# A change to a kernel

A Trainium2 kernel in raw Bass. Each change is traced through the code before it is run; then its result is given, and at the end why.

## The inputs

From the reference program:

~~~python
D_MODEL = 1024
BATCH = 1
SEQ = 2048
DEPTH = 1
HEAD_DIM = 64
MIX_WIDTH = D_MODEL
A_WIDTH = MIX_WIDTH // 4
A_HEADS = A_WIDTH // HEAD_DIM
CHUNK = 128
B_WIDTH = MIX_WIDTH // 2
B_HEADS = B_WIDTH // HEAD_DIM
B_KV_HEADS = B_HEADS // 4
KV_WIDTH = B_KV_HEADS * HEAD_DIM
WINDOW = 128
BLOCK = WINDOW
N_BUCKETS = 32
MAX_DISTANCE = 128
C_WIDTH = MIX_WIDTH - A_WIDTH - B_WIDTH
CONV_WIDTH = 31
IN_WIDTH = 2 * A_WIDTH + B_WIDTH + 2 * KV_WIDTH + 2 * C_WIDTH
N_EXPERTS = 32
N_GROUPS = 4
EXPERTS_PER_GROUP = N_EXPERTS // N_GROUPS
TOP_K = 2
D_EXPERT = D_MODEL // 2
MOE_BLOCK = 128
ALPHA = (2 * DEPTH) ** 0.25
BETA = (8 * DEPTH) ** -0.25
LN_EPS = 1e-5
ADA_SCALE = 0.2
NEG_INF = -1e30
kernel_name = 'hybrid_gmlp_swa_conformer_grouped_moe_encoder'
_drawn_inputs = setup_inputs
def setup_inputs(seed: int = 0) -> dict:
    key = jax.random.key(seed)
    ks = iter(jax.random.split(key, 40))
    def nrm(shape, s=1.0):
        return s * jax.random.normal(next(ks), shape, jnp.float32)
    L = DEPTH
    return {
        'x': nrm((BATCH, SEQ, D_MODEL)),
        'c': nrm((BATCH, D_MODEL)),
        'ada_w': nrm((L, D_MODEL, 6 * D_MODEL), ADA_SCALE * D_MODEL ** -0.5),
        'ada_b': nrm((L, 6 * D_MODEL), 0.02),
        'w_in': nrm((L, D_MODEL, IN_WIDTH), D_MODEL ** -0.5),
        'b_in': nrm((L, IN_WIDTH), 0.02),
        'gmlp_ln_g': 1.0 + nrm((L, A_WIDTH), 0.02),
        'gmlp_ln_b': nrm((L, A_WIDTH), 0.02),
        'gmlp_ws': nrm((L, A_HEADS, CHUNK, CHUNK), CHUNK ** -0.5),
        'gmlp_bs': 1.0 + nrm((L, A_HEADS, CHUNK), 0.02),
        'attn_sink': nrm((L, B_HEADS), 0.5),
        'conv_w': nrm((L, CONV_WIDTH, C_WIDTH), CONV_WIDTH ** -0.5),
        'conv_b': nrm((L, C_WIDTH), 0.02),
        'conv_ln_g': 1.0 + nrm((L, C_WIDTH), 0.02),
        'conv_ln_b': nrm((L, C_WIDTH), 0.02),
        'w_out': nrm((L, MIX_WIDTH, D_MODEL), BETA * MIX_WIDTH ** -0.5),
        'b_out': nrm((L, D_MODEL), 0.02),
        'ln_mix_g': 1.0 + nrm((L, D_MODEL), 0.02),
        'ln_mix_b': nrm((L, D_MODEL), 0.02),
        'w_gate': nrm((L, N_EXPERTS, D_MODEL, D_EXPERT), D_MODEL ** -0.5),
        'w_up': nrm((L, N_EXPERTS, D_MODEL, D_EXPERT), D_MODEL ** -0.5),
        'w_down': nrm((L, N_EXPERTS, D_EXPERT, D_MODEL), BETA * D_EXPERT ** -0.5),
        'ln_ffn_g': 1.0 + nrm((L, D_MODEL), 0.02),
        'ln_ffn_b': nrm((L, D_MODEL), 0.02),
        'rel_bias': nrm((N_BUCKETS, B_HEADS), 0.5),
        'router_w': nrm((D_MODEL, N_EXPERTS), D_MODEL ** -0.5),
        'router_bias': nrm((N_EXPERTS,), 0.01),
    }
def setup_inputs(seed=0):
    import zlib
    import numpy as np
    out = dict(_drawn_inputs(seed))
    spreads = {}
    factors = {'gmlp_ln_g': 3.631,
     'gmlp_ln_b': 4.599,
     'gmlp_bs': 3.406,
     'attn_sink': 8.0,
     'conv_ln_g': 3.731,
     'conv_ln_b': 6.593,
     'ln_ffn_g': 2.827,
     'ln_ffn_b': 2.91}
    for name, (base, spread) in spreads.items():
        noise = np.random.default_rng([zlib.crc32(name.encode()), seed]).standard_normal(out[name].shape)
        drawn = base * np.exp(spread * noise) if base else spread * noise
        out[name] = __import__('jax').numpy.asarray(drawn.astype(out[name].dtype))
    for name, factor in factors.items():
        out[name] = (out[name] * factor).astype(out[name].dtype)
    return out
~~~

## The kernel

This version passes the check below. Parts that the changes do not touch are left out, as marked.

~~~python
import math
from contextlib import ExitStack
import numpy as np
import concourse.bass as bass
from concourse import mybir
ALU = mybir.AluOpType
ACT = mybir.ActivationFunctionType
AX = mybir.AxisListType
F32 = mybir.dt.float32
F32R = mybir.dt.float32r
I32 = mybir.dt.int32
P = 128
D = 1024
SEQ = 2048
TILES = SEQ // P
DC = D // P
# ... lines 17 to 20 left out
HALO = TAPS // 2
# ... lines 22 to 31 left out
DE = D // 2
EC = DE // P
# ... lines 34 to 36 left out
HALF = 512
BLOCKS_MAX = 64
PIECE = 2
TABLE_ROWS = 6
SETS = 4
# ... lines 42 to 107 left out
def row_of(ap, t):
    return ap[bass.ds(t, 1)].rearrange("a p n -> (a p) n")
GATE, VALUE, SGU_V, SGU_U, KEY, VAL, QUERY = range(7)
# ... lines 111 to 118 left out
EDGE = 32
SPAN = SEQ // 2
CONV_FIRST = (0, SPAN - EDGE // 2)
# ... lines 122 to 139 left out
def project_tokens(nc, io, keep):
    with ExitStack() as ctx:
        def sb(name, shape, dt=F32):
            return ctx.enter_context(nc.sbuf_tensor(name, shape, dt))
# ... lines 144 to 151 left out
        x_hi = [sb(f"x_hi_{m}", [P, DC, HALF], F32R) for m in range(2)]
# ... lines 153 to 241 left out
        def y_source(h, c, tap):
            first = EDGE + CONV_FIRST[h] - SPAN * h - HALO + tap
            return y_win[:, c, first:first + CONV_COUNT[h]]
# ... lines 245 to 249 left out
        def _(sp):
# ... lines 251 to 343 left out
            for slot in range(2):
                sp.wait_ge(cat_stored[slot], 16 * N_STAGED)
                sp.wait_ge(q_stored[slot], 16 * units_up_to(UNITS - 1, (QUERY,)))
# ... lines 347 to 349 left out
        def _(pe):
            mm, tr = nc.tensor.matmul, nc.tensor.transpose
            pe.wait_ge(consts_landed, 16 * 5)
            mm(banks[4][0:B_HEADS, :], relb[:, :], onehot, start=True, stop=True).then_inc(toe_filled, 1)
            pe.wait_ge(params_landed, 16 * N_PARAMS)
            for c in range(2):
                for hh in range(2):
                    rows, head = slice(HD * hh, HD * hh + HD), 2 * c + hh
                    out = banks[5][rows, c * P:(c + 1) * P]
                    mm(out, g_shift[:, head * HD:(head + 1) * HD], g_ws[:, head, :], start=True, stop=False)
                    last = mm(out, ident[:, 0:1].to_broadcast([P, HD]), g_bs[:, head, :], start=False, stop=True)
            last.then_inc(bias_filled, 1)
            pe.wait_ge(ada_used, DC)
            for at in range(2 * DC):
                last = mm(banks[6][:, at:at + 1], ada_sum[at // DC][:, (at % DC) * P:(at % DC + 1) * P],
                          C["ones"][:, 0:1], start=True, stop=True)
            last.then_inc(ada_summed, 1)
            def project(n):
# ... lines 368 to 375 left out
                for k in range(DC):
                    if p == 0 and side == 0:
                        pe.wait_ge(x_low, DC * macro + k + 1)
                    mm(bank[:, :], w_hi[side][:, k, :], x_hi[m][:, k, :], start=(k == 0), stop=False)
                    mm(bank[:, :], w_hi[side][:, k, :], x_lo[m][:, k, :], start=False, stop=False)
                    last = mm(bank[:, :], w_lo[side][:, k, :], x_hi[m][:, k, :], start=False, stop=(k == DC - 1))
                last.then_inc(filled, 1)
            def sum_late(i):
# ... lines 384 to 389 left out
                for q in range(4):
                    last = mm(banks[ADA_BANK][32 * q:32 * q + 32, :], ada_silu[:, k:k + 1].to_broadcast([P, 32]),
# ... lines 392 to 407 left out
            def mix(macro):
# ... lines 409 to 414 left out
                for c in range(2):
                    for i in range(4):
                        for hh in range(2):
                            head = 2 * c + hh
                            last = mm(banks[MIX_BANKS[c]][HD * hh:HD * hh + HD, i * P:(i + 1) * P],
# ... lines 420 to 429 left out
            def conv_mean(h):
# ... lines 431 to 437 left out
                for w in range(len(LN_WINDOWS[h])):
                    n = LN_WINDOWS[h][w][1]
                    for c in range(CC):
                        last = mm(banks[LN_BANKS[w]][:, 0:n], C["mean_c"], conv[:, c, conv_cols(h, w)],
                                  start=(c == 0), stop=(c == CC - 1))
                    last.then_inc(mean_filled, 1)
            def conv_var(h):
                for w in range(len(LN_WINDOWS[h])):
                    n = LN_WINDOWS[h][w][1]
                    pe.wait_ge(sq_ready, windows_before(h, w) + 1)
                    for c in range(CC):
                        last = mm(banks[LN_BANKS[w]][:, 0:n], C["mean_c"], y_win[:, c, conv_cols(h, w)],
# ... lines 450 to 472 left out
        def _(dve):
            tt, ts, stt, copy = (nc.vector.tensor_tensor, nc.vector.tensor_scalar, nc.vector.scalar_tensor_tensor,
# ... lines 475 to 479 left out
            def low(out, raw, high):
                return tt(out, raw, high, ALU.subtract)
# ... lines 482 to 503 left out
            def split_w(h, p, side):
                c = chunk_of(h, p, side)
                dve.wait_ge(w_high, c + 1)
                low(w_lo[side][:, :, :], w_raw[side][:, :, :], w_hi[side][:, :, :].bitcast(F32)).then_inc(w_low, 1)
# ... lines 508 to 511 left out
            def split_x(macro, k):
                dve.wait_ge(x_high, DC * macro + k + 1)
                low(x_lo[macro % 2][:, k, :], x_raw[:, k, :], x_hi[macro % 2][:, k, :].bitcast(F32)
# ... lines 515 to 524 left out
            copy(g_bias[:, :, :].rearrange("p a b -> p (a b)"), banks[5][:, 0:2 * P]).then_inc(bias_ready, 1)
# ... lines 526 to 567 left out
            def gate_sgu(macro):
# ... lines 569 to 580 left out
                for c in range(2):
                    index = ya_index(macro, c)
                    dve.wait_ge(cat_high, index + 1)
                    low(cat_stage[:, index % 2, 1, :].bitcast(F32R), gelu_u[:, c, :], cat_stage[:, index % 2, 0, :]
# ... lines 585 to 601 left out
            def split_yc(h):
                for w in range(len(LN_WINDOWS[h])):
                    n = LN_WINDOWS[h][w][1]
                    for c in range(CC):
                        index = yc_index(h, w, c)
                        dve.wait_ge(cat_high, index + 1)
                        low(cat_stage[:, index % 2, 1, 0:n].bitcast(F32R), conv[:, c, conv_cols(h, w)],
                            cat_stage[:, index % 2, 0, 0:n]).then_inc(cat_low, 1)
            for h in range(2):
                taps = convolve(h)
                for r in range(PER_HALF):
# ... lines 613 to 617 left out
                    if kind == VALUE:
                        if h == 1 and p == 0 and m == 0:
                            dve.wait_ge(var_filled, len(LN_WINDOWS[0]))
                            copy(y_win[:, :, 0:EDGE], y_win[:, :, SPAN:SPAN + EDGE]).then_inc(dve_steps, steps.one())
# ... lines 622 to 632 left out
                    elif kind == QUERY:
                        dve.wait_ge(kq_high, units_up_to(n, (KEY, QUERY)))
                        slot = (units_up_to(n, (QUERY,)) - 1) % 2
                        stt(q_stage[:, slot, 1, :].bitcast(F32R), bank[:, :], bias, q_stage[:, slot, 0, :], ALU.add,
                            ALU.subtract).then_inc(dve_emptied, 1)
                    if WO_AT <= n < WO_AT + 2 * WO_ROWS:
                        k, low_part = divmod(n - WO_AT, 2)
                        if low_part:
                            dve.wait_ge(wo_high, k + 1)
                            stage = wo_stage[k % 2]
                            low(stage.bitcast(F32R), stage, wo_stage_hi).then_inc(wo_low, 1)
# ... lines 644 to 689 left out
        def _(act):
# ... lines 691 to 702 left out
            def split_w(h, p, side):
# ... lines 704 to 707 left out
                nc.scalar.copy(w_hi[side][:, :, :], w_raw[side][:, :, :]).then_inc(w_high, 1)
# ... lines 709 to 712 left out
            def split_x(macro, k):
                nc.scalar.copy(x_hi[macro % 2][:, k, :], x_raw[:, k, :]).then_inc(x_high, 1)
# ... lines 715 to 728 left out
            def keep_val(macro):
                act.wait_ge(val_filled, macro + 1)
                nc.scalar.copy(v_all[:, 4 * macro:4 * macro + 4, :].rearrange("p a b -> p (a b)"),
                               banks[VAL_BANK][:, :]).then_inc(val_emptied, 1)
            def high_ya(macro):
                for c in range(2):
# ... lines 735 to 738 left out
                    nc.scalar.copy(cat_stage[:, index % 2, 0, :].bitcast(F32R), gelu_u[:, c, :]).then_inc(cat_high, 1)
# ... lines 740 to 748 left out
            def silu(h):
                for w in range(len(LN_WINDOWS[h])):
# ... lines 751 to 758 left out
                    for c in range(CC):
                        index = yc_index(h, w, c)
                        act.wait_ge(cat_stored[index % 2], 32 * (index // 2))
                        nc.scalar.copy(cat_stage[:, index % 2, 0, 0:n].bitcast(F32R), conv[:, c, cols]
                                       ).then_inc(cat_high, 1)
            for n in range(UNITS):
# ... lines 765 to 804 left out
                if WO_AT <= n < WO_AT + 2 * WO_ROWS and (n - WO_AT) % 2 == 0:
# ... lines 806 to 809 left out
                    nc.scalar.copy(wo_stage_hi.bitcast(F32R), wo_stage[k % 2]).then_inc(wo_high, 1)
# ... lines 811 to 868 left out
def attend_tokens(nc, io, keep):
    with ExitStack() as ctx:
        def sb(name, shape, dt=F32):
            return ctx.enter_context(nc.sbuf_tensor(name, shape, dt))
        def sem(name):
            return ctx.enter_context(nc.semaphore(name))
# ... lines 875 to 951 left out
        def band_cols(t):
            first = max(t - 1, 0) - (t - 1)
            return slice(P * first, P * (first + len(blocks_of_tile(t))))
        block = ctx.enter_context(nc.Block())
        @block.sync
        def _(sp):
# ... lines 958 to 974 left out
            sp.dma_start(band_bias[:, :, :], bass.AP(io["toe"], 0, [[4 * P - 1, P], [4 * P * P, B_HEADS], [1, BAND]])
# ... lines 976 to 1005 left out
        def _(pe):
            mm, tr = nc.tensor.matmul, nc.tensor.transpose
# ... lines 1008 to 1018 left out
            def scores(t, i):
# ... lines 1020 to 1025 left out
                for at, (ql, kl) in enumerate(((0, 0), (0, 1), (1, 0))):
                    for g in range(KV_HEADS):
                        rows = slice(HD * g, HD * g + HD)
                        last = mm(S[g][:, 0:n], q[rows, t % 2, i, ql, :], k_all[rows, kl, keys],
# ... lines 1030 to 1038 left out
            def project(t, i):
                if i == 0:
# ... lines 1041 to 1047 left out
                    for half in range(2):
                        cols = slice(half * HALF, (half + 1) * HALF)
                        mm(W[half][:, :], ones_r[:, :], out_bias[:, cols], start=True, stop=False)
                for k in (2 * i, 2 * i + 1):
                    if t == 0:
                        pe.wait_ge(wo_landed[k], 16)
                    for half in range(2):
                        cols = slice(half * HALF, (half + 1) * HALF)
                        mm(W[half][:, :], cat_chunk(t, k, 0), wo[:, k, 0, cols], start=False, stop=False)
                        mm(W[half][:, :], cat_chunk(t, k, 0), wo[:, k, 1, cols], start=False, stop=False)
                        last = mm(W[half][:, :], cat_chunk(t, k, 1), wo[:, k, 0, cols], start=False,
# ... lines 1059 to 1061 left out
            def weigh(t):
# ... lines 1063 to 1066 left out
                for c, b in enumerate(blocks_of_tile(t)):
                    for g in range(KV_HEADS):
                        rows = slice(HD * g, HD * g + HD)
                        last = mm(O[rows, :], v_all[:, b, rows],
# ... lines 1071 to 1082 left out
            def logits(t):
# ... lines 1084 to 1090 left out
                for k in range(DC):
                    last = mm(M[:, 0:E], h2T[:, k, :], rw[:, k, :], start=(k == 0), stop=(k == DC - 1))
                last.then_inc(logits_filled, 1)
            def positions(u):
# ... lines 1095 to 1098 left out
                for i in range(2):
                    out = M[:, P + i * E:P + (i + 1) * E]
                    mm(out, C["earlier"], mask[:, i, :], start=True, stop=False)
                    last = mm(out, C["ones"], carry[:, :], start=False, stop=(i == 0))
                last = mm(out, C["ones"], mask[:, 0, :], start=False, stop=True)
# ... lines 1104 to 1122 left out
        def _(dve):
            tt, ts, stt, copy = (nc.vector.tensor_tensor, nc.vector.tensor_scalar, nc.vector.scalar_tensor_tensor,
# ... lines 1125 to 1127 left out
            def low(out, raw, high):
                return tt(out, raw, high, ALU.subtract)
            nc.vector.memset(out_bias[:, :].bitcast(F32), 0.0).then_inc(bias_cleared, 1)
            copy(ones_r[:, :], C["ones"]).then_inc(ones_ready, 1)
# ... lines 1132 to 1180 left out
            def low_yb(t):
                dve.wait_ge(yb_high, t + 1)
                low(yb[:, t % 2, :, 1, :], O[:, :].rearrange("p (a b) -> p a b", a=QPAIRS),
# ... lines 1184 to 1202 left out
            def place(u):
# ... lines 1204 to 1229 left out
                copy(keep["routes"][:, 2 * u:2 * u + 2, :], route[:, :, :]).then_inc(route_kept, 1)
# ... lines 1231 to 1359 left out
        def _(act):
            af = nc.scalar.activation
            def keep_probs(t, i):
                n = len(blocks_of_tile(t))
                for g in range(KV_HEADS):
# ... lines 1365 to 1367 left out
                    nc.scalar.copy(pT[:, g, 0:n, i, :], T[g][:, 0:n * P].rearrange("p (a b) -> p a b", b=P)
# ... lines 1369 to 1386 left out
            for s in range(STEPS):
# ... lines 1388 to 1397 left out
                if route_of is not None:
                    for part in range(2):
# ... lines 1400 to 1402 left out
                        nc.scalar.copy(h2T[:, 4 * part:4 * part + 4, :], T[part][:, :].rearrange(
                            "p (a b) -> p a b", a=4)).then_inc(h2T_ready, 1)
                if attn is not None:
# ... lines 1406 to 1408 left out
                    nc.scalar.copy(yb[:, attn % 2, :, 0, :], O[:, :].rearrange("p (a b) -> p a b", a=QPAIRS)
# ... lines 1410 to 1415 left out
                        act.wait_ge(x1_steps, out)
                        act.wait_ge(h2_ready, out)
                    af(xn[:, :], r[:, :], ACT.Identity, bias=r_stat[:, 16:17], scale=r_stat[:, 15:16]
                       ).then_inc(xn_ready, 1)
                if route_of is not None:
                    act.wait_ge(logits_filled, route_of + 1)
                    if route_of >= 4:
                        act.wait_ge(sc_read, route_of // 2 - 1)
                    af(sc[:, route_of // 2 % 2, route_of % 2, :], M[:, 0:E], ACT.Sigmoid).then_inc(sc_ready, 1)
        @block.gpsimd
        def _(pool):
            ps = nc.gpsimd
            nc.clear_and_free_semaphores(keep["done_semaphores"])
            for s in range(STEPS):
                out = tile_at(s, 2)
                if out is not None:
                    pool.wait_ge(eps_ready, out + 1)
                    if out > 0:
                        pool.wait_ge(xn_ready, out)
                    ps.tensor_tensor(r_stat[:, 15:16], r_stat[:, 14:15], C["minus_half"], ALU.pow
                                     ).then_inc(rstd_ready, 1)
                if (u := pair_at(s, 7)) is not None:
                    if u > 0:
                        pool.wait_ge(ids_scattered, 64 * u)
                    ps.tensor_copy(token[:, :], C["token_tiles"][:, 2 * u:2 * u + 2]).then_inc(token_ready, 1)
                    pool.wait_ge(token_ready, u + 1)
                    pool.wait_ge(addr_ready, u + 1)
                    for i in range(2):
                        for choice in range(2):
                            pool.indirect_dma_start(
                                io["list"], bass.IndirectOffsetOnAxis(addr[:, i, choice:choice + 1], 0),
                                token[:, i:i + 1], None).then_inc(ids_scattered, 16)
            pool.wait_ge(ids_scattered, 32 * TILES)
def run_experts(nc, io, keep):
    with ExitStack() as ctx:
        def sb(name, shape, dt=F32):
            return ctx.enter_context(nc.sbuf_tensor(name, shape, dt))
        def sem(name):
            return ctx.enter_context(nc.semaphore(name))
        const = keep["const"]
        C = {k: const[:, a:b] for k, (a, b) in CONST.items()}
        ident = C["identity"]
        NJ = BLOCKS_MAX + 2
        gu_raw = sb("gate_up_raw", [P, 2, DC, 2 * DE])
        down_raw = sb("down_raw", [P, EC, D])
        gu_hi, gu_lo = sb("gate_up_hi", [P, DC, 2 * DE], F32R), sb("gate_up_lo", [P, DC, 2 * DE], F32R)
        down_hi, down_lo = sb("down_hi", [P, EC, D], F32R), sb("down_lo", [P, EC, D], F32R)
        x_rows = sb("x_rows", [P, D])
        x_hi, x_lo = sb("x_hi", [P, DC, P], F32R), sb("x_lo", [P, DC, P], F32R)
        gate_silu, hidden = sb("gate_silu", [P, DE]), sb("hidden", [P, DE])
        h_hi, h_lo = sb("h_hi", [P, EC, P], F32R), sb("h_lo", [P, EC, P], F32R)
        y_rows = sb("y_rows", [P, D])
        lists = sb("lists", [P, LIST_COLS], I32)
        row_index = sb("row_index", [P, 1], I32)
        zeros = sb("zeros", [P, P])
        counts, n_blocks = sb("counts", [E, 1]), sb("n_blocks", [E, 1])
        over = sb("over", [E, TILES - 1])
        block_end, first_block, blocks_of = sb("block_end", [P, E]), sb("first_block", [P, E]), sb("blocks_of", [P, E])
        ended, passed = sb("ended", [P, E]), sb("passed", [P, E])
        row_of_tile = sb("row_of_tile", [P, TILES])
        of_block = sb("of_block", [P, TABLE_ROWS + 3])
        table = sb("table", [1, TABLE_ROWS, NJ], I32)
        G, U = (ctx.enter_context(nc.psum_tensor(n, [P, DE], F32)) for n in ("psum_gate", "psum_up"))
        X = [ctx.enter_context(nc.psum_tensor(f"psum_x{i}", [P, HALF], F32)) for i in range(2)]
        Y = [ctx.enter_context(nc.psum_tensor(f"psum_y{i}", [P, HALF], F32)) for i in range(2)]
        H = ctx.enter_context(nc.psum_tensor("psum_h", [P, HALF], F32))
        N = ctx.enter_context(nc.psum_tensor("psum_counts", [P, HALF], F32))
        lists_landed, counted, table_steps, table_ready = (
            sem("lists_landed"), sem("counted"), sem("table_steps"), sem("table_ready"))
        n_blocks_ready, of_block_ready = sem("n_blocks_ready"), sem("of_block_ready")
        rows_steps, unused_cleared = sem("rows_steps"), sem("unused_cleared")
        gu_landed = [sem(f"gate_up_landed_{piece}") for piece in range(DC // PIECE)]
        down_landed = [sem(f"down_landed_{piece}") for piece in range(EC // PIECE)]
        gu_high_ready, gu_low_ready = sem("gu_high_ready"), sem("gu_low_ready")
        down_high_ready, down_low_ready = sem("down_high_ready"), sem("down_low_ready")
        index_ready, x_gathered = sem("index_ready"), sem("x_gathered")
        x_transposed, x_high_ready, x_low_ready = sem("x_transposed"), sem("x_high_ready"), sem("x_low_ready")
        gu_chunk_done, silu_ready, hidden_ready = sem("gu_chunk_done"), sem("silu_ready"), sem("hidden_ready")
        h_transposed, h_high_ready, h_low_ready = sem("h_transposed"), sem("h_high_ready"), sem("h_low_ready")
        down_chunk_done, y_emptied, y_stored = sem("down_chunk_done"), sem("y_emptied"), sem("y_stored")
        def table_value(engine, row, j, low, high):
            return engine.value_load(table[0:1, row, bass.ds(j, 1)], min_val=low, max_val=high)
        def raw_chunk(slot, k):
            return gu_raw[:, bass.ds(slot, 1), k, :].rearrange("p a b -> p (a b)")
        def blocks(engine, but=0):
            return table_value(engine, 3, but, E - but, BLOCKS_MAX - but)
        block = ctx.enter_context(nc.Block())
        @block.sync
        def _(sp):
            sp.dma_start(lists[:, :], io["list_rows"]).then_inc(lists_landed, 16)
            def load(raw, source, chunks, e, landed, low_ready, back):
                for piece in range(chunks // PIECE):
                    src = row_of(source, (chunks // PIECE) * e + piece)
                    waits = []
                    if not isinstance(e, int) or e > 0:
                        waits.append((landed[piece], 16 * e))
                    if not isinstance(e, int) or e >= back:
                        waits.append((low_ready, chunks * e + PIECE * (piece + 1) - back * chunks))
                    wait_apart(sp, (lists_landed, 16), *waits)
                    sp.dma_start(raw[:, PIECE * piece:PIECE * (piece + 1), :].rearrange("p a b -> p (a b)"), src
                                 ).then_inc(landed[piece], 16)
            def load_gate_up(e, slot):
                load(gu_raw[:, slot], io["w_gate_up"], DC, e, gu_landed, gu_low_ready, 2)
            def load_down(e):
                load(down_raw, io["w_down"], EC, e, down_landed, down_low_ready, 1)
            load_gate_up(0, 0)
            load_gate_up(1, 1)
            load_down(0)
            with sp.Fori(1, E // 2) as pair:
                for slot in range(2):
                    load_gate_up(2 * pair + slot, slot)
                    load_down(2 * pair + (slot - 1))
            load_down(E - 1)
            sp.wait_ge(table_ready, 1)
            n_unused = table_value(sp, 4, 0, 0, BLOCKS_MAX - E)
            with sp.Fori(0, n_unused) as i:
                sp.dma_start(io["y_rows"][bass.ds((BLOCKS_MAX - 1 - i) * P, P), :].rearrange("p (a b) -> p a b", b=P),
                             zeros[:, :].unsqueeze(1).to_broadcast([P, DC, P])).then_inc(unused_cleared, 16)
            sp.sem_inc(unused_cleared, 16)
            wait_apart(sp, (table_ready, 1), (unused_cleared, 16 * n_unused + 16))
        @block.gpsimd
        def _(pool):
            pool.wait_ge(lists_landed, 16)
            def gather(j):
                column = 0
                if not isinstance(j, int) or j > 0:
                    column = table_value(pool, 1, j, 0, LIST_COLS - 1)
                    wait_apart(pool, (table_ready, 1), (x_transposed, j))
                nc.gpsimd.tensor_copy(row_index[:, :], lists[:, bass.ds(column, 1)]).then_inc(index_ready, 1)
                wait_apart(pool, (table_ready, 1), (index_ready, j + 1))
                pool.indirect_dma_start(x_rows[:, :], None, io["h2_rows"],
                                        bass.IndirectOffsetOnAxis(row_index[:, 0:1], 0)).then_inc(x_gathered, 16)
            gather(0)
            pool.wait_ge(table_ready, 1)
            n = blocks(pool)
            with pool.Fori(1, n + 1) as j:
                gather(j)
        @block.tensor
        def _(pe):
            mm, tr = nc.tensor.matmul, nc.tensor.transpose
            mm(N[0:E, 0:1], keep["carry"][:, :], C["ones"][:, 0:1], start=True, stop=True).then_inc(counted, 1)
            pe.wait_ge(n_blocks_ready, 1)
            for i in range(2):
                last = mm(N[:, (i + 1) * E:(i + 2) * E], n_blocks[:, 0:1].to_broadcast([E, P]),
                          C["earlier"][0:E, 1 - i:E + 1 - i], start=True, stop=True)
            last.then_inc(counted, 1)
            pe.wait_ge(of_block_ready, 1)
            for row in range(TABLE_ROWS):
                last = mm(H[0:1, row * NJ:(row + 1) * NJ], of_block[:, row:row + 1], ident[:, 0:NJ],
                          start=True, stop=True)
            last.then_inc(counted, 1)
            def transpose_x(j):
                pe.wait_ge(x_gathered, 16 * (j + 1))
                for k in range(DC):
                    last = tr(X[k // 4][:, (k % 4) * P:(k % 4 + 1) * P], x_rows[:, k * P:(k + 1) * P], ident)
                last.then_inc(x_transposed, 1)
            def gate_up(j, e):
                pe.wait_ge(x_low_ready, j + 1)
                if not isinstance(j, int) or j > 0:
                    pe.wait_ge(hidden_ready, j)
                for k in range(DC):
                    pe.wait_ge(gu_low_ready, DC * e + (k + 1))
                    first, final = k == 0, k == DC - 1
                    gate, up = slice(0, DE), slice(DE, 2 * DE)
                    mm(G[:, :], x_hi[:, k, :], gu_hi[:, k, gate], start=first, stop=False)
                    mm(G[:, :], x_hi[:, k, :], gu_lo[:, k, gate], start=False, stop=False)
                    mm(U[:, :], x_hi[:, k, :], gu_hi[:, k, up], start=first, stop=False)
                    mm(U[:, :], x_hi[:, k, :], gu_lo[:, k, up], start=False, stop=False)
                    mm(G[:, :], x_lo[:, k, :], gu_hi[:, k, gate], start=False, stop=final)
                    mm(U[:, :], x_lo[:, k, :], gu_hi[:, k, up], start=False, stop=final).then_inc(gu_chunk_done, 1)
            def down(j, e):
                pe.wait_ge(h_low_ready, j + 1)
                pe.wait_ge(y_emptied, j + 1)
                for c in range(EC):
                    pe.wait_ge(down_low_ready, EC * e + (c + 1))
                    for half in range(2):
                        cols = slice(half * HALF, (half + 1) * HALF)
                        mm(Y[half][:, :], h_hi[:, c, :], down_hi[:, c, cols], start=(c == 0), stop=False)
                        mm(Y[half][:, :], h_hi[:, c, :], down_lo[:, c, cols], start=False, stop=False)
                    for half in range(2):
                        cols = slice(half * HALF, (half + 1) * HALF)
                        last = mm(Y[half][:, :], h_lo[:, c, :], down_hi[:, c, cols], start=False,
                                  stop=(c == EC - 1))
                    last.then_inc(down_chunk_done, 1)
            def transpose_hidden(j):
                pe.wait_ge(hidden_ready, j + 1)
                if not isinstance(j, int) or j > 0:
                    pe.wait_ge(h_low_ready, j)
                for c in range(EC):
                    last = tr(H[:, c * P:(c + 1) * P], hidden[:, c * P:(c + 1) * P], ident)
                last.then_inc(h_transposed, 1)
            transpose_x(0)
            gate_up(0, 0)
            pe.wait_ge(table_ready, 1)
            transpose_x(1)
            following = table_value(pe, 0, 1, 0, E - 1)
            transpose_hidden(0)
            gate_up(1, following)
            last_block = blocks(pe, but=1)
            with pe.Fori(1, last_block) as j:
                before = table_value(pe, 0, j - 1, 0, E - 1)
                transpose_x(j + 1)
                down(j - 1, before)
                following = table_value(pe, 0, j + 1, 0, E - 1)
                transpose_hidden(j)
                gate_up(j + 1, following)
            last_but_one = blocks(pe, but=2)
            before = table_value(pe, 0, last_but_one, 0, E - 1)
            transpose_x(last_block + 1)
            down(last_but_one, before)
            transpose_hidden(last_block)
            down(last_block, E - 1)
        @block.scalar
        def _(act):
            af = nc.scalar.activation
            def split_gate_up(e, slot, j):
                for k in range(DC):
                    if k % PIECE == 0:
                        act.wait_ge(gu_landed[k // PIECE], 16 * (e + 1))
                    if j is not None:
                        act.wait_ge(gu_chunk_done, DC * j + (k + 1))
                    nc.scalar.copy(gu_hi[:, k, :], raw_chunk(slot, k)).then_inc(gu_high_ready, 1)
            def split_down(e, j):
                for c in range(EC):
                    if c % PIECE == 0:
                        act.wait_ge(down_landed[c // PIECE], 16 * (e + 1))
                    if j is not None:
                        act.wait_ge(down_chunk_done, EC * j + (c + 1))
                    nc.scalar.copy(down_hi[:, c, :], down_raw[:, c, :]).then_inc(down_high_ready, 1)
            def split_x(j):
                act.wait_ge(x_transposed, j + 1)
                for i in range(2):
                    last = nc.scalar.copy(x_hi[:, 4 * i:4 * i + 4, :].rearrange("p a b -> p (a b)"), X[i][:, :])
                last.then_inc(x_high_ready, 1)
            def silu(j):
                act.wait_ge(gu_chunk_done, DC * (j + 1))
                af(gate_silu[:, :], G[:, :], ACT.Silu).then_inc(silu_ready, 1)
            def split_hidden(j):
                act.wait_ge(h_transposed, j + 1)
                nc.scalar.copy(h_hi[:, :, :].rearrange("p a b -> p (a b)"), H[:, :]).then_inc(h_high_ready, 1)
            def store_y(j):
                act.wait_ge(down_chunk_done, EC * (j + 1))
                act.wait_ge(y_stored, 16 * (j + 1))
                for half in range(2):
                    last = nc.scalar.copy(y_rows[:, half * HALF:(half + 1) * HALF], Y[half][:, :])
                last.then_inc(y_emptied, 1)
                act.wait_ge(y_emptied, j + 2)
                act.dma_start(io["y_rows"][bass.ds(j * P, P), :], y_rows[:, :]).then_inc(y_stored, 16)
            act.sem_inc(y_emptied, 1)
            act.sem_inc(y_stored, 16)
            split_gate_up(0, 0, None)
            act.wait_ge(table_ready, 1)
            split_x(0)
            n = blocks(act)
            next_first = table_value(act, 2, 1, 0, 1)
            after_next_first = table_value(act, 2, 2, 0, 1)
            silu(0)
            split_x(1)
            split_hidden(0)
            with act.If(next_first > 0):
                split_gate_up(table_value(act, 0, 1, 0, E - 1), table_value(act, 5, 1, 0, 1), 0)
            split_down(0, None)
            with act.If(after_next_first > 0):
                split_gate_up(table_value(act, 0, 2, 0, E - 1), table_value(act, 5, 2, 0, 1), 1)
            with act.Fori(1, n) as j:
                silu(j)
                split_x(j + 1)
                is_first = table_value(act, 2, j, 0, 1)
                with act.If(is_first > 0):
                    split_down(table_value(act, 0, j, 0, E - 1), j - 1)
                store_y(j - 1)
                next_first = table_value(act, 2, j + 2, 0, 1)
                expert, slot = table_value(act, 0, j + 2, 0, E - 1), table_value(act, 5, j + 2, 0, 1)
                split_hidden(j)
                with act.If(next_first > 0):
                    split_gate_up(expert, slot, j + 1)
            store_y(n - 1)
            wait_apart(act, (table_ready, 1), (y_stored, 16 * (n + 1)))
        @block.vector
        def _(dve):
            tt, ts, stt, copy = (nc.vector.tensor_tensor, nc.vector.tensor_scalar, nc.vector.scalar_tensor_tensor,
                                 nc.vector.tensor_copy)
            reduce, ttr = nc.vector.tensor_reduce, nc.vector.tensor_tensor_reduce
            made = Count()
            made.begin(0)
            def after():
                dve.wait_ge(table_steps, made.now())
            dve.wait_ge(counted, 1)
            copy(counts[:, :], N[0:E, 0:1]).then_inc(table_steps, made.one())
            after()
            ts(over[:, :], C["tile_starts"][0:E, :], counts[:, 0:1], None, ALU.is_lt).then_inc(table_steps, made.one())
            after()
            reduce(n_blocks[:, :], over[:, :], AX.X, ALU.add).then_inc(table_steps, made.one())
            after()
            ts(n_blocks[:, :], n_blocks[:, :], 1.0, None, ALU.add).then_inc(n_blocks_ready, 1)
            nc.vector.memset(zeros[:, :], 0.0).then_inc(table_steps, made.one())
            dve.wait_ge(counted, 2)
            copy(block_end[:, :], N[:, E:2 * E]).then_inc(table_steps, made.one())
            copy(first_block[:, :], N[:, 2 * E:3 * E]).then_inc(table_steps, made.one())
            after()
            tt(blocks_of[:, :], block_end[:, :], first_block[:, :], ALU.subtract).then_inc(table_steps, made.one())
            number = C["token_tiles"][:, 0:1]
            ts(ended[:, :], block_end[:, :], number, None, ALU.is_le).then_inc(table_steps, made.one())
            after()
            expert, column, is_first, n_all, n_fewer, odd, n_ended, n_passed, live = (
                of_block[:, i:i + 1] for i in range(TABLE_ROWS + 3))
            reduce(n_ended, ended[:, :], AX.X, ALU.add).then_inc(table_steps, made.one())
            ttr(passed[:, :], ended[:, :], blocks_of[:, :], 1.0, 0.0, ALU.mult, ALU.add, n_passed
                ).then_inc(table_steps, made.one())
            after()
            ttr(passed[:, :], ended[:, :], C["alternating"], 1.0, 0.0, ALU.mult, ALU.add, odd
                ).then_inc(table_steps, made.one())
            ts(expert, n_ended, float(E - 1), None, ALU.min).then_inc(table_steps, made.one())
            ts(live, n_ended, E - 0.5, None, ALU.is_lt).then_inc(table_steps, made.one())
            tt(n_passed, number, n_passed, ALU.subtract).then_inc(table_steps, made.one())
            tt(n_all, block_end[:, E - 1:E], number, ALU.subtract).then_inc(table_steps, made.one())
            ts(n_fewer, block_end[:, E - 1:E], -1.0, float(BLOCKS_MAX), ALU.mult, ALU.add
               ).then_inc(table_steps, made.one())
            after()
            ts(is_first, n_passed, 0.5, None, ALU.is_lt).then_inc(table_steps, made.one())
            tt(n_passed, n_passed, live, ALU.mult).then_inc(table_steps, made.one())
            after()
            tt(is_first, is_first, live, ALU.mult).then_inc(table_steps, made.one())
            stt(column, expert, float(TILES), n_passed, ALU.mult, ALU.add).then_inc(table_steps, made.one())
            after()
            tt(live, live, live, ALU.mult).then_inc(of_block_ready, 1)
            dve.wait_ge(counted, 3)
            copy(table[:, :, :].rearrange("p a b -> p (a b)"), H[0:1, 0:TABLE_ROWS * NJ]).then_inc(table_ready, 1)
            def low(out, raw, high):
                return tt(out, raw, high.bitcast(F32), ALU.subtract)
            def split_gate_up(e, slot):
                for k in range(DC):
                    dve.wait_ge(gu_high_ready, DC * e + (k + 1))
                    low(gu_lo[:, k, :], raw_chunk(slot, k), gu_hi[:, k, :]).then_inc(gu_low_ready, 1)
            def split_down(e):
                for c in range(EC):
                    dve.wait_ge(down_high_ready, EC * e + (c + 1))
                    low(down_lo[:, c, :], down_raw[:, c, :], down_hi[:, c, :]).then_inc(down_low_ready, 1)
            def split_x(j):
                dve.wait_ge(x_high_ready, j + 1)
                for i in range(2):
                    last = low(x_lo[:, 4 * i:4 * i + 4, :].rearrange("p a b -> p (a b)"), X[i][:, :],
                               x_hi[:, 4 * i:4 * i + 4, :].rearrange("p a b -> p (a b)"))
                last.then_inc(x_low_ready, 1)
            def hide(j):
                dve.wait_ge(silu_ready, j + 1)
                tt(hidden[:, :], gate_silu[:, :], U[:, :], ALU.mult).then_inc(hidden_ready, 1)
            def split_hidden(j):
                dve.wait_ge(h_high_ready, j + 1)
                low(h_lo[:, :, :].rearrange("p a b -> p (a b)"), H[:, :],
                    h_hi[:, :, :].rearrange("p a b -> p (a b)")).then_inc(h_low_ready, 1)
            split_gate_up(0, 0)
            split_x(0)
            dve.wait_ge(table_ready, 1)
            n = blocks(dve)
            next_first = table_value(dve, 2, 1, 0, 1)
            after_next_first = table_value(dve, 2, 2, 0, 1)
            hide(0)
            split_x(1)
            split_hidden(0)
            with dve.If(next_first > 0):
                split_gate_up(table_value(dve, 0, 1, 0, E - 1), table_value(dve, 5, 1, 0, 1))
            split_down(0)
            with dve.If(after_next_first > 0):
                split_gate_up(table_value(dve, 0, 2, 0, E - 1), table_value(dve, 5, 2, 0, 1))
            with dve.Fori(1, n) as j:
                hide(j)
                split_x(j + 1)
                is_first = table_value(dve, 2, j, 0, 1)
                with dve.If(is_first > 0):
                    split_down(table_value(dve, 0, j, 0, E - 1))
                next_first = table_value(dve, 2, j + 2, 0, 1)
                expert, slot = table_value(dve, 0, j + 2, 0, E - 1), table_value(dve, 5, j + 2, 0, 1)
                split_hidden(j)
                with dve.If(next_first > 0):
                    split_gate_up(expert, slot)
            routes = keep["routes"]
            rows = Count()
            rows.begin(0)
            def after_rows():
                dve.wait_ge(rows_steps, rows.now())
            dve.wait_ge(hidden_ready, n)
            one_hot = gate_silu[:, 0:TILES * E].rearrange("p (t e) -> p t e", e=E)
            for choice in range(2):
                e_of, place = routes[:, :, 3 * choice], routes[:, :, 3 * choice + 1]
                tt(one_hot, C["e_plus_1"].unsqueeze(1).to_broadcast([P, TILES, E]),
                   e_of.unsqueeze(2).to_broadcast([P, TILES, E]), ALU.subtract).then_inc(rows_steps, rows.one())
                after_rows()
                ts(gate_silu[:, 0:TILES * E], gate_silu[:, 0:TILES * E], 1.0, None, ALU.is_equal
                   ).then_inc(rows_steps, rows.one())
                after_rows()
                tt(one_hot, one_hot, first_block[:, :].unsqueeze(1).to_broadcast([P, TILES, E]), ALU.mult
                   ).then_inc(rows_steps, rows.one())
                after_rows()
                reduce(row_of_tile[:, :], one_hot, AX.X, ALU.add).then_inc(rows_steps, rows.one())
                after_rows()
                stt(keep["y_index"][:, :, choice], row_of_tile[:, :], float(P), place, ALU.mult, ALU.add
                    ).then_inc(rows_steps, rows.one())
def combine(nc, io, keep):
    with ExitStack() as ctx:
        def sb(name, shape, dt=F32):
            return ctx.enter_context(nc.sbuf_tensor(name, shape, dt))
        def sem(name):
            return ctx.enter_context(nc.semaphore(name))
        minus_half = keep["const"][:, CONST["minus_half"][0]:CONST["minus_half"][1]]
        out_gain, out_shift = sb("out_gain", [P, D]), sb("out_shift", [P, D])
        gain2 = sb("gain2", [P, D])
        y_a, y_b, x1 = (sb(n, [P, SETS, D]) for n in ("y_a", "y_b", "x1_again"))
        index = sb("index", [P, SETS, 2], I32)
        gate = sb("gate", [P, SETS, 2])
        stat = sb("stat", [P, SETS, 20])
        rows_landed = sem("out_rows_landed")
        gathered, x1_moved = ([sem(f"{name}_{b}") for b in range(SETS)] for name in ("gathered", "x1_moved"))
        index_ready, weighed, steps, var_ready, rstd_ready, out_ready = (
            sem(name) for name in ("y_index_ready", "weighed", "out_norm_steps", "var_ready", "rstd_ready", "out_ready"))
        centred, scaled = sem("centred"), sem("scaled")
        block = ctx.enter_context(nc.Block())
        def tiles(engine, body):
            for b in range(SETS):
                body(0, b)
            with engine.Fori(1, TILES // SETS) as i:
# ... lines 1837 to 1870 left out
        def _(pool):
            ps = nc.gpsimd
            pool.wait_ge(rows_landed, 48)
            def fetch(i, b):
                t = SETS * i + b
                ps.tensor_copy(index[:, b, :], keep["y_index"][:, bass.ds(t, 1), :].rearrange("p a b -> p (a b)")
                               ).then_inc(index_ready, 1)
                ps.tensor_copy(gate[:, b, :], keep["routes"][:, bass.ds(t, 1), 2:6:3].rearrange("p a b -> p (a b)")
                               ).then_inc(index_ready, 1)
                wait_apart(pool, (rows_landed, 48), (index_ready, 2 * (t + 1)))
                for choice, y in enumerate((y_a, y_b)):
                    pool.indirect_dma_start(y[:, b, :], None, io["y_rows"], bass.IndirectOffsetOnAxis(
# ... lines 1883 to 1913 left out
        def _(act):
            def body(i, b):
                act.wait_ge(gathered[b], 32 * (i + 1))
                act.wait_ge(index_ready, 2 * (SETS * i + b + 1))
                nc.scalar.activation(y_a[:, b, :], y_a[:, b, :], ACT.Copy, scale=gate[:, b, 0:1]
# ... lines 1919 to 1934 left out
        def _(dve):
            tt, ts, stt = nc.vector.tensor_tensor, nc.vector.tensor_scalar, nc.vector.scalar_tensor_tensor
            n = Count()
            def body(i, b):
# ... lines 1939 to 1943 left out
                stt(y_b[:, b, :], y_b[:, b, :], gate[:, b, 1:2], y_a[:, b, :], ALU.mult, ALU.add
# ... lines 1945 to 1962 left out
def build(nc, io):
    with ExitStack() as ctx:
        keep = {
            name: ctx.enter_context(nc.sbuf_tensor(name, shape, dt))
# ... lines 1967 to 1977 left out
def kernel(**inputs):
# ... lines 1979 to 1986 left out
    def pieces(w):
        n = w.shape[-1]
        return w.reshape(-1, PIECE, P, n).transpose(0, 2, 1, 3).reshape(-1, P, PIECE * n)
# ... lines 1990 to 2052 left out
~~~

## The check

Each version is built for the chip and then run in the instruction-level simulator with its race detector on. The run must end, and the outputs must be finite and agree with the reference within bounds. A version can fail by a data race, a semaphore race, a deadlock, NaN or inf, wrong values, a read of memory that it has not written, or a refusal by the build. The simulator fills memory that was never written with NaN and refuses most reads of bytes that still belong to an earlier tile.

## Change 1, to the kernel above

~~~diff
--- before.py
+++ after.py
@@ -1577,7 +1577,7 @@
                     pe.wait_ge(gu_low_ready, DC * e + (k + 1))
                     first, final = k == 0, k == DC - 1
                     gate, up = slice(0, DE), slice(DE, 2 * DE)
-                    mm(G[:, :], x_hi[:, k, :], gu_hi[:, k, gate], start=first, stop=False)
+                    mm(G[0:64, :], x_hi[:, k, 0:64], gu_hi[:, k, gate], start=first, stop=False)
                     mm(G[:, :], x_hi[:, k, :], gu_lo[:, k, gate], start=False, stop=False)
                     mm(U[:, :], x_hi[:, k, :], gu_hi[:, k, up], start=first, stop=False)
                     mm(U[:, :], x_hi[:, k, :], gu_lo[:, k, up], start=False, stop=False)
~~~

### Trace

1. The diff has one hunk, in `gate_up` on the tensor queue. The first matmul of each chunk k into `G` changes from `mm(G[:, :], x_hi[:, k, :], gu_hi[:, k, gate], start=first, stop=False)` to output `G[0:64, :]` with stationary `x_hi[:, k, 0:64]`. The moving operand `gu_hi[:, k, gate]` (128 partitions, 512 columns), the flags and all semaphores stay. The PSUM tensor `G` ([P, 512] fp32, one 2 KiB bank) is touched on partitions 0 to 63 only by this instruction.

2. Legality. The stationary operand is K=128 rows by M=64 columns, so the output has 64 partitions, and `G[0:64, :]` has 64. Output start partition is 0, column count 512 fp32, one bank. The slice `x_hi[:, k, 0:64]` starts at partition 0 with unit step in F32R, written by the scalar copy in `split_x`. Is a 64-partition output refused? The passing code writes `banks[5][rows, ...]` with 64 rows from a 64-column stationary slice, a same-shaped pattern, and the Trainium skill's PSUM page allows any M by quadrants. The shapes agree, so no refusal shows here.

3. Flags for k=0. `first = k == 0` is True, so the changed matmul carries start. The PSUM page says that a first matmul clears the written-bits over the whole bank times the quadrants it writes: for M=64, quadrants 0 and 1, partitions 0 to 63. Bits of partitions 64 to 127 of `G` are left as they were. The next line, `mm(G[:, :], x_hi[:, k, :], gu_lo[:, k, gate], start=False, stop=False)`, covers all 128 partitions without start. In partitions 0 to 63 it adds. In 64 to 127 it adds where the bit is set and overwrites where it is clear.

4. First block, j=0, e=0. What do the bits of `G` in partitions 64 to 127 hold? `G` is a fresh PSUM tensor in `run_experts`, but its bank was used by earlier phases (`project_tokens`, `attend_tokens`), whose PSUM allocations are partly in omitted lines. If an earlier matmul in that bank left bits set, the `gu_lo` product adds onto stale data, finite if it was written. If no matmul touched it, bits may be clear and it overwrites, or the read of unwritten memory could be flagged. Which of these holds for j=0 rests on lines left out, though eight banks are used here and earlier phases name many banks, so finite stale data is likely.

5. Second block, j=1. `pe.wait_ge(hidden_ready, j)` holds until block 0 is consumed, then k=0 restarts. Partitions 0 to 63 are cleared and overwritten. In partitions 64 to 127 every column's bit was set by block 0's `gu_lo` matmul, and nothing cleared it, as scalar reads do not. So block 1's sums there add onto block 0's sums. By block j the upper half holds the running sum of all blocks, up to 64 of them.

6. Value of the missing term as well. For every k from 0 to 7, the `x_hi * gu_hi` product is computed only for stationary columns 0 to 63. Columns of `x_hi` are token rows of the block, so output partitions 64 to 127 get just `x_hi * gu_lo` plus `x_lo * gu_hi`. Do these small corrections carry the product? `gu_lo = raw - gu_hi` and `x_lo = X - x_hi` are rounding remainders of the F32R split, far smaller than the main term. So the gate for tokens 64 to 127 of each block is near zero (or stale), regardless of the bits.

7. Does it reach the output? `silu` reads `G[:, :]` whole into `gate_silu`, `hide` multiplies by `U[:, :]`, which is still complete, and `down` and `store_y` write every row of `y_rows`. Rows 64 to 127 of a block are real tokens when an expert has over 64 routed. With 2048 tokens, TOP_K 2 and 32 experts, the mean is 128 per expert, so the first block normally holds many rows past 64. With gate near 0, silu is near 0, and those FFN outputs nearly vanish; stale data makes them differ further. `combine` gathers these rows with weights into the final norm.

8. Order and hangs. `gu_chunk_done` still rides on the last `U` matmul of the chunk, and counts are unchanged: 8 per block. Matmuls complete in program order by the tensor page, so `silu` waits for all of them as before. No new race and no deadlock follow.

9. NaN question. Could unwritten PSUM in partitions 64 to 127 be accumulated at j=0? Under written-bits that are clear, the `gu_lo` matmul overwrites; under bits that an earlier matmul set, that matmul wrote those columns. Either way the value is finite, unless an omitted layout differs. A stale sum through Silu stays finite.

10. Forecast: the certain fault on every schedule is the lost main gate product for half of each block's rows, with accumulation across blocks added to it. Finite wrong values are expected; a stale-PSUM refusal is the lesser alternative.

Verdict before the run: it gives wrong values (chance of passing: 2 in 100).

### Result

The version read memory that it had not written, or went out of bounds.

~~~text
RuntimeError: Attempt to read data for psum tensor psum_gate (id: 17) accessed memory that's potentially conflicting with
  - psum_scores0 (line 914, 
~~~

## Trying a fix

Steps 3 and 4 found it: `psum_gate` (id: 17) is `G`, and its unopened upper half still belongs to `psum_scores0`, allocated at line 914; the message is cut there. A second `start=first` matmul over partitions 64 to 127 also restores step 6's missing product.

~~~diff
--- before.py
+++ after.py
@@ -1579,4 +1579,5 @@
                     gate, up = slice(0, DE), slice(DE, 2 * DE)
                     mm(G[0:64, :], x_hi[:, k, 0:64], gu_hi[:, k, gate], start=first, stop=False)
+                    mm(G[64:128, :], x_hi[:, k, 64:128], gu_hi[:, k, gate], start=first, stop=False)
                     mm(G[:, :], x_hi[:, k, :], gu_lo[:, k, gate], start=False, stop=False)
                     mm(U[:, :], x_hi[:, k, :], gu_hi[:, k, up], start=first, stop=False)
~~~

The two halves open all four quadrants of `G` before `gu_lo` accumulates, and each row gets its main product for every k. Clearing is per quadrant, so the second start leaves the first half's bits set. No count changes, since neither half increments a semaphore. The remaining risk is a refusal of an F32R output starting at partition 64; `banks[5][rows, ...]` starts there too, though its dtype is not shown, so that risk is small. Chance of passing: 88 in 100.

The patched version was refused by the build.

~~~text
DOES NOT COMPILE: (Matmult: I-8937)Source Kernel "kernel:"File "kernel.py",line 1581 [INTERNAL_ERROR] [NCC_IXCG864] ISA check failed
 6# 0x000055784C2B959B in bin/walrus_driver
[cut]
~~~

### A second try, on top of the first

The first try's cause still fits, but its patch fell short: the build refuses it, so the simulator never tested it. The message (its tail is cut) names `kernel.py`, line 1581, a Matmult, and the ISA check NCC_IXCG864. The hunk starts at 1577 with `pe.wait_ge(gu_low_ready`, so 1580 is the narrow matmul and 1581 the added one. Change 1 alone got past the build, with F32R and 64 columns at partition 0; the added line differs in that its output starts at partition 64, which is thus likely what F32R may not do. A repair that keeps the added line can write `G[64:128, :]` with another dtype. The bias matmuls into `banks[5][rows, ...]` take F32 `ident` to partition 64, so the added line reads both operands as F32, as `low` already does with `bitcast(F32)`.

~~~diff
--- before.py
+++ after.py
@@ -1579,5 +1579,6 @@
                     gate, up = slice(0, DE), slice(DE, 2 * DE)
                     mm(G[0:64, :], x_hi[:, k, 0:64], gu_hi[:, k, gate], start=first, stop=False)
-                    mm(G[64:128, :], x_hi[:, k, 64:128], gu_hi[:, k, gate], start=first, stop=False)
+                    mm(G[64:128, :], x_hi[:, k, 64:128].bitcast(F32), gu_hi[:, k, gate].bitcast(F32), start=first,
+                       stop=False)
                     mm(G[:, :], x_hi[:, k, :], gu_lo[:, k, gate], start=False, stop=False)
                     mm(U[:, :], x_hi[:, k, :], gu_hi[:, k, up], start=first, stop=False)
~~~

F32 matmuls to partition 64 already build in this kernel, and the stored bytes are the same, so the product keeps at least its precision. Both halves are opened at k = 0 before `gu_lo` accumulates over all 128 partitions. The group now mixes F32 and F32R matmuls, both accumulating fp32 in PSUM. The risk left is another encoding rule for F32 with 512 moving columns at that position; counts and waits are untouched. Chance of passing: 88 in 100.

The patched version passed the check.

The run confirms that `G[64:128, :]` builds with F32 operands, passes the simulator (not run on a chip) and restores the missing product. It cures the fault and keeps the narrowed line, at the price of one more matmul per chunk, seven in place of six. That the F32R output at partition 64 caused the refusal is borne out: only the operand dtype changed. "F32 `ident`" in `banks[5]` rests on left-out lines, so that precedent was a guess.

## Why change 1 failed

The deciding rule is on the Trainium skill's PSUM page: start clears written-bits only in the bank and in the 32-partition quadrants that the matmul writes. A later matmul without start adds wherever a bit is still set, and the add reads what the bank held. Before the change the first matmul of each block covered all 128 partitions of `G`, so start reached all four quadrants and the `gu_lo` matmul found only fresh sums.

The runs showed a second limit: the added matmul, with F32R operands and its output starting at partition 64, is refused by the build, while the same matmul in F32 is accepted. The same page says that float32r matmuls force all four column groups, which is a likely reason.

A chip would be harmed by the change too (not run): by that page it raises no error, adds onto stale data where bits are set, and the upper rows lack `x_hi * gu_hi`.

The trace in hindsight. Step 10 went wrong: "Finite wrong values are expected; a stale-PSUM refusal is the lesser alternative." Steps 3 and 4 had the cause, but step 4 said "could be flagged" only of memory that no matmul had touched, not of an earlier tensor's bytes. What was assumed was that finite stale contents let the run continue. The check says that most reads of bytes still belonging to an earlier tile are refused, and an accumulating matmul makes such a read. It comes at the first block, before any output is compared.

Step 9 asked only whether the stale value was finite, not whether the read was allowed. The lost product of step 6 is real, but the run stopped before values were compared; the patched version computes it for all rows.

To carry over. When a start matmul is narrowed in partitions while a later matmul of its group stays wide, check whose written-bits remain in the uncovered quadrants. Where a bit is set, an accumulate there adds to the bank's old contents; if those bytes still belong to an earlier tensor, this check refuses the read, and if they are the tensor's own old sums, the values come out wrong on a chip. When the missing part is supplied by a second matmul, check that its dtype allows the output's start partition.
